# A change to a kernel

A Trainium2 kernel in Tile. Each change is traced through the code before it is run; then its result is given, and at the end why.

## The inputs

From the reference program:

~~~python
D_MODEL = 1024
BATCH = 1
SEQ = 512
DEPTH = 1
GRID_W = 64
CTX_LEN = 256
D_CONV = 1024
CONV_WIDTH = 31
N_HEADS = 8
QK_NOPE = 128
QK_ROPE = 64
V_DIM = 128
Q_LORA = 384
KV_LORA = 256
ROPE_THETA = 10000.0
Q_BLOCK = 128
ATTN_SCALE = (QK_NOPE + QK_ROPE) ** -0.5
D_FF = ((8 * D_MODEL // 3 + 255) // 256) * 256
EPS = 1e-6
_OFF_Q = 2 * D_CONV
_OFF_KV = _OFF_Q + Q_LORA
_OFF_KR = _OFF_KV + KV_LORA
_OFF_GATE = _OFF_KR + QK_ROPE
D_IN = _OFF_GATE + 2 * D_MODEL
kernel_name = "hybrid_conformer_mla_dit_block"
_first_inputs = setup_inputs
_narrow_inputs = setup_inputs
~~~

The reference program's inputs, by name, type and shape:

~~~text
x: float32 [1, 512, 1024]
c: float32 [1, 1024]
ctx: float32 [1, 256, 1024]
c_ctx: float32 [1024]
w_mod: float32 [1, 1024, 6144]
b_mod: float32 [1, 6144]
g_mix: float32 [1, 1024]
g_ffn: float32 [1, 1024]
w_in: float32 [1, 1024, 4800]
g_q: float32 [1, 384]
g_kv: float32 [1, 256]
w_uq: float32 [1, 384, 1536]
w_ukv: float32 [1, 256, 2048]
w_o_mla: float32 [1, 1024, 1024]
w_dw: float32 [1, 31, 1024]
b_dw: float32 [1, 1024]
ln_g: float32 [1, 1024]
ln_b: float32 [1, 1024]
w_pw: float32 [1, 1024, 1024]
w_out: float32 [1, 1024, 1024]
w_13: float32 [1, 1024, 5632]
w_2: float32 [1, 2816, 1024]
g_final: float32 [1024]
~~~

## The kernel

This version passes the check below. Parts that the changes do not touch are left out, as marked.

~~~python
import itertools
from contextlib import ExitStack, contextmanager
import numpy as np
import concourse.bass as bass
import concourse.tile as tile
from concourse import mybir
from concourse._compat import with_exitstack
F32 = mybir.dt.float32
F32R = mybir.dt.float32r
AF = mybir.ActivationFunctionType
ALU = mybir.AluOpType
AX = mybir.AxisListType
ET = mybir.EngineType
PSUM = bass.MemoryType.PSUM
P = 128
D = 1024
KD = D // P
S = 512
C = 256
H = 8
TAPS = 31
PAD = TAPS // 2
FF = 2816
KF = FF // P
EPS = 1e-6
WB = 512
NB0 = 2
NB1 = 7
W_BUFS = 6
MODS = (3, 3, 3)
MCOLS = (2, 4, 7)
UPAD = 544
UW = 520
HW = 258
WARM = (34,)
EARLY = 3
SCALE = (128 + 64) ** -0.5
VEC = {}
_off = 0
for _n, _w in (("cs", 16), ("b_mod", 48), ("g_mix", 8), ("g_ffn", 8), ("g_q", 3), ("g_kv", 2),
               ("b_dw", 8), ("ln_g", 8), ("ln_b", 8), ("g_final", 8)):
    VEC[_n] = (_off, _off + _w)
    _off += _w
NVEC = _off
@with_exitstack
def block_kernel(ctx: ExitStack, tc: tile.TileContext, I, out):
    nc = tc.nc
    pe, act, dve, pool, sp = nc.tensor, nc.scalar, nc.vector, nc.gpsimd, nc.sync
    cp = ctx.enter_context(tc.tile_pool(name="cp", bufs=1))
    wp = ctx.enter_context(tc.tile_pool(name="wp", bufs=3))
    ap = ctx.enter_context(tc.tile_pool(name="ap", bufs=58))
    tp = ctx.enter_context(tc.tile_pool(name="tp", bufs=3))
    sm = ctx.enter_context(tc.tile_pool(name="sm", bufs=4))
    bp = ctx.enter_context(tc.tile_pool(name="bp", bufs=4))
    pp = ctx.enter_context(tc.tile_pool(name="pp", bufs=1, space=PSUM))
    dp = ctx.enter_context(tc.tile_pool(name="dp", bufs=1, space=bass.MemoryType.DRAM))
    spill = [dp.tile([P, S], F32, name=f"spill{i}") for i in range(EARLY)]
    gate_ws = [None] * EARLY
    count = [0]
    def nm(s):
        count[0] += 1
        return f"{s}{count[0]}"
    @contextmanager
    def later(offset):
        tc.cur_priority += offset
        yield
        tc.cur_priority -= offset
    def slot(dt=F32, n=512):
        return ap.tile([P, n], dt, tag="act", name=nm("a"))
    def temp(n=512, dt=F32):
        return tp.tile([P, n], dt, tag="tmp", name=nm("t"))
    def small(n, tag="sm"):
        return sm.tile([P, n], F32, tag=f"{tag}{n}", name=nm("s"))
    def pair():
        return (bp.tile([P, 512], F32R, tag="ph", name=nm("ph"), bufs=3),
                bp.tile([P, 512], F32R, tag="pl", name=nm("pl"), bufs=3))
    def split_scaled(src, hi, lo):
        act.activation(hi, src, AF.Copy, scale=SCALE)
        dve.scalar_tensor_tensor(out=lo, in0=src, scalar=SCALE, in1=hi.bitcast(F32), op0=ALU.mult, op1=ALU.subtract)
    def split(src, hi, lo):
        act.copy(hi, src)
        dve.tensor_tensor(out=lo, in0=src, in1=hi.bitcast(F32), op=ALU.subtract)
    def load_w(src, n=1024):
        raw = wp.tile([P, n], F32, tag="wr", name=nm("wr"))
        sp.dma_start(out=raw, in_=src)
        return raw
    def w_slots(n):
        return tuple([wp.tile([P, WB], F32R, tag=t, name=nm(t), bufs=W_BUFS)[:, 0:min(WB, n - a)] for a in range(0, n, WB)]
                     for t in ("wh", "wl"))
    def wc(tiles, o, n=P):
        return tiles[o // WB][:, o % WB:o % WB + n]
    def w_hi(w, raw):
        for i, h in enumerate(w[0]):
            act.copy(h, raw[:, i * WB:i * WB + h.shape[-1]])
    def w_lo(w, raw, eng=None):
        for i, (h, l) in enumerate(zip(*w)):
            (eng or dve).tensor_tensor(out=l, in0=raw[:, i * WB:i * WB + h.shape[-1]], in1=h.bitcast(F32), op=ALU.subtract)
    def split_w(raw, n=1024, eng=None):
        w = w_slots(n)
        w_hi(w, raw)
        w_lo(w, raw, eng)
        return w
    def wtile(src, n=1024):
        return split_w(load_w(src, n), n)
    def mm3(ps, wh, wl, ah, al, first, last):
        pe.matmul(ps, lhsT=wh, rhs=ah, start=first, stop=False)
        pe.matmul(ps, lhsT=wh, rhs=al, start=False, stop=False)
        pe.matmul(ps, lhsT=wl, rhs=ah, start=False, stop=last)
    def gemm(ps, w, acts, sl=slice(None)):
        wh, wl = w
        n = len(acts)
        for k, (ah, al) in enumerate(acts):
            mm3(ps, wc(wh, k * P), wc(wl, k * P), ah[:, sl], al[:, sl], k == 0, k == n - 1)
    vec = cp.tile([P, NVEC], F32, name="vec")
    sp.dma_start(out=vec, in_=I["vec"])
    cst = cp.tile([P, 1152], F32, name="cst")
    ident, cos_t, sin_t = cst[:, 0:128], cst[:, 128:640], cst[:, 640:1152]
    stackr = cp.tile([P, 512], F32R, name="stackr")
    def v(name, i=None, n=1):
        a, b = VEC[name]
        return vec[:, a:b] if i is None else vec[:, a + i:a + i + n]
    ones = cp.tile([P, P], F32, name="ones")
    dve.memset(ones, 1.0)
    mhalf = cp.tile([P, 4], F32, name="mhalf")
    dve.memset(mhalf, -0.5)
    sc = cp.tile([P, 16], F32, name="sc")
    act.activation(sc, vec[:, 0:16], AF.Silu)
    bm1 = cp.tile([P, 16], F32, name="bm1")
    dve.tensor_scalar(out=bm1[:, 0:8], in0=v("b_mod", 8, 8), scalar1=1.0, scalar2=None, op0=ALU.add)
    dve.tensor_scalar(out=bm1[:, 8:16], in0=v("b_mod", 32, 8), scalar1=1.0, scalar2=None, op0=ALU.add)
    modc = cp.tile([P, 32], F32, name="modc")
    def rstd_cols(ps, n, nb):
        var = small(nb, "var")
        dve.tensor_scalar(out=var, in0=ps, scalar1=1.0 / n, scalar2=EPS, op0=ALU.mult, op1=ALU.add)
        r = small(nb, "rst")
        pool.tensor_tensor(out=r, in0=var, in1=mhalf[:, 0:nb], op=ALU.pow)
        return r
    def spread(r, nb, psp):
        dg = temp(nb * P)
        dve.tensor_tensor(
            out=dg.rearrange("p (b j) -> p b j", b=nb),
            in0=ident.unsqueeze(1).to_broadcast([P, nb, P]),
            in1=r.unsqueeze(2).to_broadcast([P, nb, P]), op=ALU.mult)
        bc = psp(nb * P)
        pe.matmul(bc, lhsT=ones, rhs=dg, start=True, stop=True)
        return bc
    def colsum(ps, sq, nb, first, last):
        for b in range(nb):
            pe.matmul(ps[:, b:b + 1], lhsT=sq[:, b * P:(b + 1) * P], rhs=ones[:, 0:1],
                      start=first and b == 0, stop=last and b == nb - 1)
    def ps_x(n=512):
        return pp.tile([P, 512], F32, tag="x", name=nm("px"), bufs=4)[:, 0:n]
    def ps_s():
        return pp.tile([P, 1024], F32, tag="s", name=nm("ps"), bufs=2)
    hx = [(slot(F32R), slot(F32R)) for _ in range(KD)]
    def wide():
        return bp.tile([P, 768], F32, tag="p", name=nm("p"))
    def mod_steps(c, after, acc):
        acc += [slot(), slot()]
        for kc in range(8):
            for e in range(2):
                md = wide()[:, 0:512]
                dve.tensor_copy(out=md[:, 0:1], in_=after[:, 0:1])
                sp.dma_start(out=md, in_=I["w_mod25"][c, kc, :, e * 512:e * 512 + 512])
                if kc:
                    dve.scalar_tensor_tensor(out=acc[e], in0=md, scalar=sc[:, 2 * kc:2 * kc + 1], in1=acc[e], op0=ALU.mult, op1=ALU.add)
                else:
                    dve.tensor_scalar(out=acc[e], in0=md, scalar1=sc[:, 2 * kc:2 * kc + 1], scalar2=None, op0=ALU.mult)
                yield
    def mod_chunk(c, after):
        acc = []
        pump(mod_steps(c, after, acc), 99)
        return acc
    def mod_cols(c, acc):
        ps = ps_x(8)
        for i in range(8):
            pe.matmul(ps[:, i:i + 1], lhsT=acc[i // 4][:, (i % 4) * P:(i % 4 + 1) * P], rhs=ones[:, 0:1], start=True, stop=True)
        col = modc[:, c * 8:c * 8 + 8]
        dve.tensor_tensor(out=col, in0=ps, in1=bm1[:, 8:16] if c == 2 else v("b_mod", 16 + c * 8, 8), op=ALU.add)
        if c == 0:
            dve.tensor_scalar(out=col, in0=col, scalar1=0.5, scalar2=None, op0=ALU.mult)
        elif c == 2:
            dve.tensor_tensor(out=col, in0=col, in1=v("g_ffn", 0, 8), op=ALU.mult)
    xs, mods, wq, hcs = [], [], [], []
    def md_tile():
        return bp.tile([P, 2 * UW], F32, tag="ur", name=nm("md"), bufs=4)[:, 0:D]
    def row_tile(j):
        t = bp.tile([P, 2 * UPAD], F32, tag="u", name=nm("row"), bufs=2)[:, 0:D]
        sp.dma_start(out=t, in_=I["crow"][:, j * D:j * D + D])
        return t
    def load_md(k):
        t = md_tile()
        sp.dma_start(out=t, in_=I["w_mod1"][k])
        return t
    def load_mod(k):
        t = [slot() for _ in range(2)]
        for j in range(2):
            sp.dma_start(out=t[j], in_=I["w_mod0"][k, :, 512 * j:512 * j + 512])
        mods.append((t, load_md(k)))
        t = wide()[:, 0:384]
        sp.dma_start(out=t, in_=I["w_kv"][k])
        wq.append(t)
    ab = ps_s()
    accx = [ab[:, 0:512], ab[:, 512:1024], ps_x()]
    tiny = ps_x
    def row_dot(md, row, col):
        dve.scalar_tensor_tensor(out=md, in0=md, scalar=1.0, in1=row, op0=ALU.mult, op1=ALU.mult, accum_out=col)
    mod_s = cp.tile([P, 32], F32, name="mod_s")
    def shift_dots(k):
        ps = tiny(2)
        for kc in range(8):
            pe.matmul(ps, lhsT=mods[k][0][kc // 4][:, (kc % 4) * P:(kc % 4 + 1) * P], rhs=sc[:, 2 * kc:2 * kc + 2],
                      start=kc == 0, stop=kc == 7)
        act.copy(mod_s[:, 2 * k:2 * k + 2], ps)
    def scale_dot(k):
        row_dot(mods[k][1], crow, mod_s[:, 16 + k:17 + k])
    def warm(n):
        ps = tiny(P)
        for _ in range(n):
            pe.matmul(ps, lhsT=ones, rhs=ones, start=True, stop=True)
    def shift_scale(k):
        ss = small(2, "ss")
        act.activation(ss[:, 0:1], mod_s[:, 2 * k:2 * k + 1], AF.Identity, bias=v("b_mod", k))
        dve.tensor_scalar(out=ss[:, 1:2], in0=mod_s[:, 16 + k:17 + k], scalar1=bm1[:, k:k + 1], scalar2=v("g_mix", k),
                          op0=ALU.add, op1=ALU.mult)
        return ss
    def pump(it, n):
        for _ in range(n):
            if next(it, it) is it:
                break
    kva, qa, kvac, cw = [], [], [], []
    conv, o_t = [None] * KD, [None] * H
    def mm_steps(ps, w, acts):
        wh, wl = w
        n = len(acts)
        for k, (ah, al) in enumerate(acts):
            a_, b_ = wc(wh, k * P), wc(wl, k * P)
            for i, (l, r) in enumerate(((a_, ah), (a_, al), (b_, ah))):
                pe.matmul(ps, lhsT=l, rhs=r, start=k == 0 and i == 0, stop=k == n - 1 and i == 2)
                yield
    def conv_steps(i, wg=None, wa=None):
        u = bp.tile([P, 2, UPAD], F32R, tag="u", name=nm("u"), bufs=2)
        yield u
        ps = ps_x()
        yield from mm_steps(ps, wg() if wg else wtile(I["w_in"][3 + KD + i]), hx)
        sg = temp()
        act.activation(sg, ps, AF.Tanh, scale=0.5)
        ps = ps_x()
        yield from mm_steps(ps, wa() if wa else wtile(I["w_in"][3 + i]), hx)
        pool.memset(u[:, :, 0:PAD].bitcast(F32), 0.0)
        pool.memset(u[:, :, PAD + S:].bitcast(F32), 0.0)
        dve.scalar_tensor_tensor(out=sg, in0=sg, scalar=1.0, in1=ps, op0=ALU.add, op1=ALU.mult)
        split(sg, u[:, 0, PAD:PAD + S], u[:, 1, PAD:PAD + S])
    def tap_rows(u, g):
        ur = bp.tile([P, 2, UW], F32R, tag="ur", name=nm("ur"), bufs=4)
        for s_ in range(4):
            pool.dma_start(out=ur[32 * s_:32 * s_ + 32].bitcast(F32), in_=u[32 * g:32 * g + 32, :, 8 * s_:8 * s_ + UW].bitcast(F32))
        return ur
    def tap_group(w, ur, g, parts):
        ps = ps_s()
        for q in range(2):
            dst = ps[:, q * 512:q * 512 + HW]
            for m in range(2):
                o = (2 * g + m) * P
                x = 4 * m + HW * q
                mm3(dst, wc(w[0], o), wc(w[1], o), ur[:, 0, x:x + HW], ur[:, 1, x:x + HW], m == 0, m == 1)
        e = bp.tile([P, 2 * HW], F32, tag="e", name=nm("e"), bufs=3)
        act.activation(e.rearrange("p (q n) -> p q n", q=2), ps.rearrange("p (q n) -> p q n", q=2)[:, :, 0:HW], AF.Copy, scale=0.5)
        for j in range(4):
            pool.dma_start(out=parts[j][32 * g:32 * g + 32, :], in_=e[32 * j:32 * j + 32, j:j + S])
    def tap_sum(i, parts):
        a = parts[0]
        conv[i] = a
        dve.scalar_tensor_tensor(out=a, in0=parts[1], scalar=v("b_dw", i), in1=a, op0=ALU.add, op1=ALU.add)
        for t in parts[2:]:
            dve.tensor_tensor(out=a, in0=a, in1=t, op=ALU.add)
    def evac(ps, n=512):
        h, l = slot(F32R), slot(F32R)
        split(ps, h, l)
        return h, l
    vt = {}
    def prep_v(wh, wl, g):
        tiles = []
        for j in range(3):
            ps = ps_x()
            for b in range(2):
                tb = 2 * j + b
                for k in range(2):
                    ah, al = kva[k] if tb < 4 else kvac[k]
                    o = (tb if tb < 4 else tb - 4) * P
                    dst = ps[:, b * 256:(b + 1) * 256]
                    rh, rl = wc(wh, k * 256, 256), wc(wl, k * 256, 256)
                    pe.matmul(dst, lhsT=ah[:, o:o + P], rhs=rh, start=k == 0, stop=False)
                    pe.matmul(dst, lhsT=ah[:, o:o + P], rhs=rl, start=False, stop=False)
                    pe.matmul(dst, lhsT=al[:, o:o + P], rhs=rh, start=False, stop=k == 1)
            tiles.append(evac(ps))
        vt[g] = tiles
    kt = {}
    def prep_kx(wh, wl, base):
        ps = ps_x()
        for k in range(2):
            o = base + k * P
            mm3(ps, wc(wh, o), wc(wl, o), kva[k][0], kva[k][1], k == 0, k == 1)
        return evac(ps)
    def prep_kc(wh, wl, base, h, kx):
        ps = ps_x(C)
        for k in range(2):
            o = base + k * P
            mm3(ps, wc(wh, o), wc(wl, o), kvac[k][0], kvac[k][1], k == 0, k == 1)
        kc = slot(F32R)
        split(ps, kc[:, 0:C], kc[:, C:2 * C])
        kt[h] = (kx, (kc[:, 0:C], kc[:, C:2 * C]))
    qn, qs = {}, {}
    def prep_qn(wh, wl, h):
        ps = ps_x()
        for k in range(3):
            mm3(ps, wc(wh, k * P), wc(wl, k * P), qa[k][0], qa[k][1], k == 0, k == 2)
        qn[h] = slot(F32R), slot(F32R)
        split_scaled(ps, *qn[h])
    def prep_qr(wh, wl):
        ps = ps_x()
        for k in range(3):
            o = 384 + k * P
            mm3(ps, wc(wh, o), wc(wl, o), qa[k][0], qa[k][1], k == 0, k == 2)
        return rope_split(rope_ts(ps))
    def rope_ts(ps):
        ts = []
        for tab in (cos_t, sin_t):
            t = temp()
            dve.tensor_tensor(out=t, in0=ps, in1=tab, op=ALU.mult)
            ts.append(t)
        return ts
    def rope_split(ts):
        o = []
        for t in ts:
            o.append(pair())
            split(t, *o[-1])
        return o
    def rope_sum(ps, terms, e):
        for i, hl in enumerate(terms):
            o = (2 * e + i) * P
            for j, x in enumerate(hl):
                pe.matmul(ps, lhsT=stackr[:, o:o + P], rhs=x, start=i + j == 0, stop=i + j == 2)
    def stack_q(h, terms):
        ps = ps_x()
        rope_sum(ps, terms, h % 2)
        t = slot(F32R)
        act.activation(t, ps, AF.Copy, scale=SCALE)
        dve.scalar_tensor_tensor(out=t[64:128, :], in0=ps[64:128, :], scalar=SCALE, in1=t[64:128, :].bitcast(F32),
                                 op0=ALU.mult, op1=ALU.subtract)
        qs[h] = t
    def prep(h):
        o = h % 2 * D
        n = 640 if o else D
        w = wtile(I["w_uq"][h // 2, :, o:o + n], n)
        if o:
            prep_qn(*w, h)
            kx = prep_kx(*w, n - 256)
            prep_kc(*w, n - 256, h, kx)
            return
        terms = prep_qr(*w)
        prep_qn(*w, h)
        kx = prep_kx(*w, n - 256)
        prep_kc(*w, n - 256, h, kx)
        stack_q(h, terms)
        prep_v(*wtile(I["w_uv"][h // 2], 512), h // 2)
        stack_q(h + 1, terms)
    def scores(h, qb):
        qh, ql = qn[h]
        (kxh, kxl), (kch, kcl) = kt[h]
        s = ps_s()
        q0 = qb * P
        for i, (l, rx_, rc_) in enumerate((
                (qh, kxh, kch), (qh, kxl, kcl), (ql, kxh, kch),
                (qs[h], krh, krc[:, 0:C]), (qs[h], krl, krc[:, C:2 * C]))):
            pe.matmul(s[:, 0:512], lhsT=l[:, q0:q0 + P], rhs=rx_, start=i == 0, stop=i == 4)
            pe.matmul(s[:, 512:768], lhsT=l[:, q0:q0 + P], rhs=rc_, start=i == 0, stop=i == 4)
        nmx = small(1, "nmx")
        dve.reduce_max(nmx, s[:, 0:768], axis=AX.X, negate=True)
        p = wide()
        den = small(1, "den")
        act.activation(p, s[:, 0:768], AF.Exp, bias=nmx, accum_out=den)
        r = small(1, "r")
        dve.reciprocal(r, den)
        act.activation(p, p, AF.Copy, scale=r)
        return p
    def attend(h, ps_, urs):
        g, e = h // 2, h % 2
        po = ps_x()
        w = wtile(I["w_dwx"][h])
        parts = [slot() for _ in range(4)]
        for kb in range(6):
            pt = ps_x()
            for qb in range(4):
                pe.transpose(pt[:, qb * P:(qb + 1) * P], ps_[qb][:, kb * P:(kb + 1) * P], ident)
            ph, pl = pair()
            split(pt, ph, pl)
            vh, vl = vt[g][kb // 2]
            o = (kb % 2) * 256 + e * P
            mm3(po, vh[:, o:o + P], vl[:, o:o + P], ph, pl, kb == 0, kb == 5)
            if 1 <= kb <= 4:
                tap_group(w, urs[kb - 1], kb - 1, parts)
        a = slot()
        act.copy(a, po)
        o_t[h] = a
        return parts
    def gate_steps(i):
        ps = ps_x()
        yield from mm_steps(ps, gate_ws[i], hx)
        t = slot()
        act.activation(t, ps, AF.Tanh, scale=0.5)
        pool.dma_start(out=spill[i], in_=t)
    def gate_w(i, after=None):
        raw = wp.tile([P, D], F32, tag="wr", name=nm("wr"))
        if after is not None:
            act.copy(raw[:, 0:1], after[:, 0:1])
        sp.dma_start(out=raw, in_=I["w_in"][i])
        return split_w(raw)
    def gate(i, after=None, w=None):
        w = w or gate_w(i, after)
        ps = ps_x()
        gemm(ps, w, hx)
        t = slot()
        act.activation(t, ps, AF.Tanh, scale=0.5)
        return t
    sg_mla = [None] * KD
    def gate_mla(i, after=None, w=None):
        sg_mla[i] = gate(19 + KD + i, after, w)
    with tc.manual_schedule(engines={ET.PE, ET.DVE, ET.Activation, ET.Pool, ET.SP}):
        for k in range(KD):
            t = slot()
            sp.dma_start(out=t, in_=I["xT"][:, k, :])
            xs.append(t)
        crow = row_tile(0)
        sp.dma_start(out=ident, in_=I["cst"][:, 0:128])
        for k in range(4):
            load_mod(k)
        ssq = slot()
        for k in range(KD):
            sq = ssq if k == 0 else temp()
            act.activation(sq, xs[k], AF.Square)
            if k:
                dve.tensor_tensor(out=ssq, in0=ssq, in1=sq, op=ALU.add)
        act.activation(crow, crow, AF.Silu)
        warm(WARM[0])
        st = tiny(4)
# ... lines 447 to 455 left out
        for k in range(KD):
# ... lines 457 to 459 left out
            if k == 4:
                WS = [(I["w_qa"][j], D) for j in range(3)] + [(I["w_in"][3 + o], D) for o in (KD, 0, KD + 1, 1)]
                WS += [(I["w_in"][19 + KD - EARLY + i], D) for i in range(EARLY)] + [(I["w_in"][1], D), (I["w_in"][2], D)]
                WS += [(I["w_uq"][0, :, 0:D], D), (I["w_in"][0], D), (I["w_uv"][0], 512)]
                raws, ws, loaded = [load_w(*w_) for w_ in WS[:3]], [], [3]
                sp.dma_start(out=cst[:, 128:1152], in_=I["cst"][:, 128:1152])
                ccrow = row_tile(1)
                mats = slot()
                sp.dma_start(out=mats, in_=I["cst"][:, 1152:1664])
                cs = [slot() for _ in range(4)]
                for j in range(4):
                    sp.dma_start(out=cs[j], in_=I["ctxT"][:, j, :])
                ctxs = [cs[i // 2][:, (i % 2) * C:(i % 2) * C + C] for i in range(KD)]
            hh, hl = hx[k]
            t = temp()
            dve.scalar_tensor_tensor(out=t, in0=xs[k], scalar=ss[:, 1:2], in1=rx if k else bc, op0=ALU.mult, op1=ALU.mult)
            act.activation(hh, t, AF.Identity, bias=ss[:, 0:1])
            if k == 0:
# ... lines 478 to 498 left out
            if k == KD - 1:
                ws.append(split_w(raws.pop(0)))
                raws.append(load_w(*WS[3]))
                loaded[0] = 4
        def squares(srcs, n):
            o = []
            for p_ in srcs:
                sq = slot(n=n)
                act.activation(sq, p_, AF.Square)
                o.append(sq)
            return o
        def added(o):
            for sq in o[1:]:
                dve.tensor_tensor(out=o[0], in0=o[0], in1=sq, op=ALU.add)
            return o[0]
        def diag(r, n):
            dg = slot(n=n)
            dve.tensor_tensor(
                out=dg.rearrange("p (b j) -> p b j", b=n // P),
                in0=ident.unsqueeze(1).to_broadcast([P, n // P, P]),
                in1=r.unsqueeze(2).to_broadcast([P, n // P, P]), op=ALU.mult)
            return dg
        def bcast(dg, n):
            bc = tiny(n)
            pe.matmul(bc, lhsT=ones, rhs=dg, start=True, stop=True)
            o = slot(n=n)
            act.copy(o, bc)
            return o
        def latent_t(srcs, g, bc, dst, n):
            ts = []
            for i, s_ in enumerate(srcs):
                t = slot(n=n)
                dve.scalar_tensor_tensor(out=t, in0=s_, scalar=v(g, i), in1=bc, op0=ALU.mult, op1=ALU.mult)
                act.copy(dst[i][0], t)
                ts.append(t)
            return ts
        def latent_lo(ts, dst):
            for i, t in enumerate(ts):
                dve.tensor_tensor(out=dst[i][1], in0=t, in1=dst[i][0].bitcast(F32), op=ALU.subtract)
# ... lines 538 to 542 left out
        for _ in range(2):
            h_ = slot(F32R)
            kvac.append((h_[:, 0:C], h_[:, C:2 * C]))
        def fill():
            for j in range(3):
                yield from mm_steps(accq[j], ws[j], hx)
            for i in range(2):
                it = conv_steps(i, lambda: ws[3 + 2 * i], lambda: ws[4 + 2 * i])
                us.append(next(it))
                yield from it
            for i in range(EARLY):
                gate_ws[i] = ws[7 + i]
                yield from gate_steps(i)
        def nxt_w(n=1):
            for _ in range(n):
                ws.append(split_w(raws.pop(0), WS[len(ws)][1]))
                if loaded[0] < len(WS):
                    raws.append(load_w(*WS[loaded[0]]))
                    loaded[0] += 1
        def dot():
            k = len(done)
            done.append(k)
            row_dot(mds[k], ccrow, mod_s[:, 24 + k:25 + k])
            if k + 4 < KD:
                mds.append(load_md(k + 4))
        done, us = [], []
        F = fill()
# ... lines 570 to 573 left out
        kq = added(squares(accx[0:2], S))
        pump(F, 9)
        colsum(st_kv, kq, 4, True, True)
        r_kv = rstd_cols(st_kv, 256, 4)
# ... lines 578 to 580 left out
        dg_kv = diag(r_kv, S)
        pump(F, 14)
        bc_kv = bcast(dg_kv, S)
        act.copy(stackr, mats)
        pump(F, 9)
        qq = squares(accq[0:1], S)
        rope_sum(accx[2], tk, 0)
# ... lines 588 to 591 left out
        dve.tensor_tensor(out=krl, in0=accx[2], in1=krh.bitcast(F32), op=ALU.subtract)
        pump(F, 18)
        qq += squares(accq[1:2], S)
        dve.tensor_tensor(out=qq[0], in0=qq[0], in1=qq[1], op=ALU.add)
# ... lines 596 to 598 left out
        dot()
        pump(F, 23)
        qq += squares(accq[2:3], S)
        q2 = slot()
# ... lines 603 to 605 left out
        dot()
        pump(F, 6)
        for i, sq in enumerate(cq):
            colsum(st_c, sq, 2, i == 0, i == KD - 1)
        r_c = rstd_cols(st_c, D, 2)
        dg_c = diag(r_c, C)
        pump(F, 4)
        colsum(st_q, qq[0], 4, True, True)
        r_q = rstd_cols(st_q, 384, 4)
        dot()
        dg_q = diag(r_q, S)
        pump(F, 14)
        bc_q = bcast(dg_q, S)
        tq = latent_t([accq[0], accq[1], q2], "g_q", bc_q, qa, S)
        nxt_w()
        latent_lo(tq, qa)
        dot()
        pump(F, 10)
        rc = bcast(dg_c, C)
        dot()
# ... lines 626 to 628 left out
        dot()
        pump(F, 14)
        ssc = cp.tile([P, 16], F32, name="ssc")
        dve.tensor_tensor(out=ssc[:, 0:8], in0=mod_s[:, 0:16].rearrange("p (k e) -> p k e", e=2)[:, :, 1], in1=v("b_mod", 0, 8), op=ALU.add)
        dve.tensor_tensor(out=ssc[:, 8:16], in0=mod_s[:, 24:32], in1=bm1[:, 0:8], op=ALU.add)
        dve.tensor_tensor(out=ssc[:, 8:16], in0=ssc[:, 8:16], in1=v("g_mix", 0, 8), op=ALU.mult)
        nxt_w()
        pump(F, 24)
        ts = []
        for k in range(KD + 1):
            if k < KD:
                t = temp(C)
                dve.scalar_tensor_tensor(out=t, in0=ctxs[k], scalar=ssc[:, 8 + k:9 + k], in1=rc, op0=ALU.mult, op1=ALU.mult)
                hc = slot(F32R)
                hcs.append((hc[:, 0:C], hc[:, C:2 * C]))
                act.activation(hcs[k][0], t, AF.Identity, bias=ssc[:, k:k + 1])
                ts.append(t)
            if k:
                dve.scalar_tensor_tensor(out=hcs[k - 1][1], in0=ts[k - 1], scalar=ssc[:, k - 1:k], in1=hcs[k - 1][0].bitcast(F32),
# ... lines 648 to 650 left out
            if k:
                pump(F, 6)
        nxt_w()
        pump(F, 12)
        nxt_w()
        pump(F, 12)
        pkv = ps_x()
        gemm(pkv[:, 0:C], ws[10], hcs)
        pump(F, 12)
        gemm(pkv[:, C:2 * C], ws[11], hcs)
        kq = squares([pkv[:, 0:C], pkv[:, C:2 * C]], C)
        nxt_w()
        wu = ws[12]
        kq = added(kq)
        pump(F, 99)
        colsum(st_c2, kq, 2, True, True)
        r_c2 = rstd_cols(st_c2, 256, 2)
        terms = prep_qr(*wu)
        dg_c = diag(r_c2, C)
        nxt_w()
        prep_qn(*wu, 0)
        bc_c = bcast(dg_c, C)
        pkr = ps_x(C)
        gemm(pkr, ws[13], hcs)
        latent_lo(latent_t([pkv[:, 0:C], pkv[:, C:2 * C]], "g_kv", bc_c, kvac, C), kvac)
        nxt_w()
        split(pkr, krc[:, 0:C], krc[:, C:2 * C])
        stack_q(0, terms)
        kx = prep_kx(*wu, 768)
        stack_q(1, terms)
        prep_kc(*wu, 768, 0, kx)
        prep_v(*ws[14], 0)
    parts = None
    for h in range(H):
        urs = [tap_rows(us[h], g) for g in range(4)]
        pr = [scores(h, qb) for qb in range(2)]
        if h < 6:
            it = conv_steps(h + 2)
            us.append(next(it))
            pump(it, 24)
        pr += [scores(h, qb) for qb in range(2, 4)]
        if h < 6:
            pump(it, 99)
        if parts:
            tap_sum(h - 1, parts)
        if h + 1 < H:
            prep(h + 1)
        if h == 6:
            gate_mla(0, o_t[4])
        if h == 7:
            gate_mla(1, o_t[5])
            gate_mla(2, o_t[5])
        parts = attend(h, pr, urs)
    tap_sum(7, parts)
    for i in range(3, KD):
        gate_mla(i, o_t[6])
    if True:
        maccs = [[], [], []]
        mods_it = itertools.chain(*(mod_steps(i, o_t[7], maccs[i]) for i in range(3)))
        tot = slot()
        for i in range(1, KD):
            dve.tensor_tensor(out=tot, in0=conv[0] if i == 1 else tot, in1=conv[i], op=ALU.add)
        sg_conv = [gate(19 + i, o_t[6]) for i in range(2)]
        mean = ps_x()
        pe.matmul(mean, lhsT=ones, rhs=tot, start=True, stop=True)
        ssq = slot()
        for i in range(KD):
            dve.scalar_tensor_tensor(out=conv[i], in0=mean, scalar=-1.0 / D, in1=conv[i], op0=ALU.mult, op1=ALU.add)
            sq = temp() if i else ssq
            act.activation(sq, conv[i], AF.Square)
            if i:
                dve.tensor_tensor(out=ssq, in0=ssq, in1=sq, op=ALU.add)
        for i in range(2, 7 - EARLY):
            sg_conv.append(gate(19 + i, o_t[6]))
            pump(mods_it, MODS[0])
        st = ps_x(4)
        colsum(st, ssq, 4, True, True)
        sg_conv.append(gate(19 + 7 - EARLY, o_t[6]))
        for i in range(EARLY):
            t = slot()
            act.copy(t[:, 0:1], o_t[6][:, 0:1])
            sp.dma_start(out=t, in_=spill[i])
            sg_conv.append(t)
        oa = []
        for h in range(H):
            a, b = slot(F32R), slot(F32R)
            split(o_t[h], a, b)
            oa.append((a, b))
        bc = spread(rstd_cols(st, D, 4), 4, ps_x)
        yc = []
        for i in range(KD):
            dve.tensor_tensor(out=conv[i], in0=conv[i], in1=bc, op=ALU.mult)
            t = temp()
            act.activation(t, conv[i], AF.Silu, bias=v("ln_b", i), scale=v("ln_g", i))
            a, b = slot(F32R), slot(F32R)
            split(t, a, b)
            yc.append((a, b))
        m1 = []
        for i in range(KD):
            w = wtile(I["w_o"][i])
            ps = ps_x()
            gemm(ps, w, oa)
            dve.scalar_tensor_tensor(out=sg_mla[i], in0=sg_mla[i], scalar=1.0, in1=ps, op0=ALU.add, op1=ALU.mult)
            m1.append(sg_mla[i])
            pump(mods_it, MODS[1])
        mg = []
        for i in range(KD):
            w = wtile(I["w_pw"][i])
            ps = ps_x()
            gemm(ps, w, yc)
            t = sg_conv[i]
            dve.scalar_tensor_tensor(out=t, in0=t, scalar=1.0, in1=ps, op0=ALU.add, op1=ALU.mult)
            dve.tensor_tensor(out=t, in0=t, in1=m1[i], op=ALU.add)
            a, b = slot(F32R), slot(F32R)
            split(t, a, b)
            mg.append((a, b))
            pump(mods_it, MODS[2])
            if i in MCOLS:
                mod_cols(MCOLS.index(i), maccs[MCOLS.index(i)])
        HALF = (slice(0, 256), slice(256, 512))
# ... lines 771 to 773 left out
        def out_tile(i, ps, sl, hf):
            dve.scalar_tensor_tensor(out=x2[i][:, sl], in0=ps, scalar=modc[:, i:i + 1], in1=x2[i][:, sl], op0=ALU.mult, op1=ALU.add)
            for q in hf:
                sq = temp(256)
                act.activation(sq, x2[i][:, HALF[q]], AF.Square)
                if i == 0:
                    dve.tensor_copy(out=ssqs[q], in_=sq)
                else:
                    dve.tensor_tensor(out=ssqs[q], in0=ssqs[q], in1=sq, op=ALU.add)
        for i in range(KD):
            t = slot() if i < 5 else bp.tile([P, 2 * UW], F32, tag="ur", name=nm("x2"), bufs=4)[:, 0:S]
            act.copy(t[:, 0:1], m1[0][:, 0:1])
            sp.dma_start(out=t, in_=I["xT"][:, i, :])
            x2.append(t)
        for i in range(5):
            ps = ps_x()
            gemm(ps, wtile(I["w_out"][i]), mg)
            out_tile(i, ps, slice(0, 512), (0, 1))
        wo = {i: wtile(I["w_out"][i]) for i in (5, 6, 7)}
        hx2 = [(slot(F32R), slot(F32R)) for _ in range(KD)]
        gt = []
        def glu(pa, pb):
            a = temp()
            act.activation(a, pa, AF.Silu)
            t = temp()
            dve.tensor_tensor(out=t, in0=pb, in1=a, op=ALU.mult)
            h, l = pair() if len(gt) >= KF - 3 else (slot(F32R), slot(F32R))
            split(t, h, l)
            gt.append((h, l))
        def half(i, q, hooks={}):
            ps = ps_x(256)
            wh, wl = wo[i]
            for k in range(KD):
                if k in hooks:
                    hooks[k]()
                mm3(ps, wc(wh, k * P), wc(wl, k * P), mg[k][0][:, HALF[q]], mg[k][1][:, HALF[q]], k == 0, k == KD - 1)
            return ps
        def half_out(i, q, ps):
            sl = HALF[q]
            dve.scalar_tensor_tensor(out=x2[i][:, sl], in0=ps, scalar=modc[:, i:i + 1], in1=x2[i][:, sl], op0=ALU.mult, op1=ALU.add)
            sq = temp(256)
            act.activation(sq, x2[i][:, sl], AF.Square)
            if i < 7:
                dve.tensor_tensor(out=ssqs[q], in0=ssqs[q], in1=sq, op=ALU.add)
            return sq
        st, bcs, dgs, sq7 = [None, None], [None, None], [None, None], [None, None]
        def n_part(q):
            st[q] = ps_x(2)
            colsum(st[q], ssqs[q], 2, True, False)
        def n_sum(q):
            colsum(st[q], sq7[q], 2, False, True)
        def n_diag(q, r):
            dgs[q] = temp(256)
            dve.tensor_tensor(
                out=dgs[q].rearrange("p (b j) -> p b j", b=2),
                in0=ident.unsqueeze(1).to_broadcast([P, 2, P]),
                in1=r.unsqueeze(2).to_broadcast([P, 2, P]), op=ALU.mult)
        def n_bcast(q):
            bcs[q] = ps_x(256)
            pe.matmul(bcs[q], lhsT=ones, rhs=dgs[q], start=True, stop=True)
        pend = []
        def n_lo():
            if pend:
                q, k, t = pend.pop()
                hh, hl = hx2[k]
                dve.scalar_tensor_tensor(out=hl[:, HALF[q]], in0=t, scalar=modc[:, 8 + k:9 + k], in1=hh[:, HALF[q]].bitcast(F32),
                                         op0=ALU.add, op1=ALU.subtract)
        def n_hx(q, *ks):
            sl = HALF[q]
            for k in ks:
                t = temp(256)
                dve.scalar_tensor_tensor(out=t, in0=x2[k][:, sl], scalar=modc[:, 16 + k:17 + k], in1=bcs[q], op0=ALU.mult, op1=ALU.mult)
                act.activation(hx2[k][0][:, sl], t, AF.Identity, bias=modc[:, 8 + k:9 + k])
                n_lo()
                pend.append((q, k, t))
        def mm_half(ps, w, k, q):
            mm3(ps[:, HALF[q]], wc(w[0], k * P), wc(w[1], k * P), hx2[k][0][:, HALF[q]], hx2[k][1][:, HALF[q]], k == 0, k == KD - 1)
# ... lines 851 to 912 left out
        PARTS = ((0, 8), (8, 16), (16, 22))
        def ff_tile(i, ps, sl, hf):
            dve.scalar_tensor_tensor(out=x2[i][:, sl], in0=ps, scalar=modc[:, 24 + i:25 + i], in1=x2[i][:, sl], op0=ALU.mult, op1=ALU.add)
            for q in hf:
                sq = temp(256)
                act.activation(sq, x2[i][:, HALF[q]], AF.Square)
                if i == 0:
                    dve.tensor_copy(out=ssqs[q], in_=sq)
                else:
                    dve.tensor_tensor(out=ssqs[q], in0=ssqs[q], in1=sq, op=ALU.add)
        def w_2(i):
            return [wtile(I["w_2"][i, :, a * P:b * P], (b - a) * P) for a, b in PARTS]
        def w2_gemm(ps, ws, sl, hooks={}):
            for (a, b), (wh, wl) in zip(PARTS, ws):
                for k in range(a, b):
                    if k in hooks:
                        hooks[k]()
                    o = (k - a) * P
                    mm3(ps, wc(wh, o), wc(wl, o), gt[k][0][:, sl], gt[k][1][:, sl], k == 0, k == KF - 1)
# ... lines 932 to 936 left out
        i = KD - 1
        st, dg, xg = [None, None], [None, None], [slot() for _ in range(KD)]
        def f_part(q):
            st[q] = ps_x(2)
            colsum(st[q], ssqs[q], 2, True, False)
        def f_sum(q, sq):
            colsum(st[q], sq, 2, False, True)
            r = rstd_cols(st[q], D, 2)
            dg[q] = temp(256)
            dve.tensor_tensor(
                out=dg[q].rearrange("p (b j) -> p b j", b=2),
                in0=ident.unsqueeze(1).to_broadcast([P, 2, P]),
                in1=r.unsqueeze(2).to_broadcast([P, 2, P]), op=ALU.mult)
        def f_out(q):
            sl = HALF[q]
            bc = ps_x(256)
            pe.matmul(bc, lhsT=ones, rhs=dg[q], start=True, stop=True)
            for k in range(0, KD, 2):
                t = slot()
                for e in range(2):
                    dve.tensor_tensor(out=t[:, HALF[e]], in0=xg[k + e][:, sl], in1=bc, op=ALU.mult)
                if k < KD - 2:
                    sp.dma_start(out=out[k:k + 2, :, sl].rearrange("k p s -> p k s"), in_=t.rearrange("p (k s) -> p k s", k=2))
                else:
                    for e in range(2):
                        sp.dma_start(out=out[k + e, :, sl], in_=t[:, HALF[e]])
        def f_tile(ps, q):
            sl = HALF[q]
            dve.scalar_tensor_tensor(out=x2[i][:, sl], in0=ps, scalar=modc[:, 24 + i:25 + i], in1=x2[i][:, sl], op0=ALU.mult, op1=ALU.add)
            sq = temp(256)
            act.activation(sq, x2[i][:, sl], AF.Square)
            act.activation(xg[i][:, sl], x2[i][:, sl], AF.Copy, scale=v("g_final", i))
            return sq
        with tc.manual_schedule(engines={ET.PE, ET.DVE, ET.Activation, ET.Pool}):
# ... lines 971 to 973 left out
            for k in range(KD - 1):
                act.activation(xg[k], x2[k], AF.Copy, scale=v("g_final", k))
            ps = ps_x(256)
            w2_gemm(ps, ws, HALF[1], {1: lambda: f_part(0), 4: lambda: f_sum(0, sq), 11: lambda: f_out(0), 18: lambda: f_part(1)})
            f_sum(1, f_tile(ps, 1))
            f_out(1)
def _rope_consts():
    f32 = np.float32
    t = np.arange(S)
    inv = (f32(10000.0) ** (-np.arange(0, 32, 2, dtype=f32) / f32(32))).astype(f32)
    tab = np.zeros((P, 1664), f32)
    for r in range(P):
        pos = (t // 64 if r % 64 < 32 else t % 64).astype(f32)
        ang = (pos * inv[r % 16]).astype(f32)
        tab[r, 128:640] = np.cos(ang)
        tab[r, 640:1152] = np.sin(ang) if r % 32 < 16 else -np.sin(ang)
    tab[:, 0:128] = np.eye(P, dtype=f32)
    i = np.arange(P)
    for e in range(2):
        src = 64 * e + i % 64
        for j, row in enumerate((src, src ^ 16)):
            tab[row, 1152 + (2 * e + j) * P + i] = 1.0
    return tab
def _cols(a):
    a = np.asarray(a).reshape(-1, P)
    return a.T
def _tiles(w):
    k, n = w.shape
    return np.ascontiguousarray(w.reshape(k // P, P, n // P, P).transpose(2, 1, 0, 3)).reshape(n // P, P, k)
def _layout(i):
    i = {n: np.asarray(a) for n, a in i.items()}
    w_in = i["w_in"][0]
    a, g, q, kv, kr, gc, gm = np.split(w_in, [1024, 2048, 2432, 2688, 2752, 3776], axis=1)
    w_kv = np.concatenate([kv, kr, kr], axis=1)
    uq = i["w_uq"][0].reshape(3, P, 4, 2, 192)
    ukv = i["w_ukv"][0].reshape(2, P, H, 2, P)
    qn = uq[..., :P].transpose(3, 2, 1, 0, 4).reshape(2, 4, P, 384)
    qr = uq[..., P:].transpose(2, 1, 0, 3, 4).reshape(4, P, 384)
    uk = ukv[:, :, :, 0].transpose(2, 1, 0, 3).reshape(4, 2, P, 256)
    mod = i["w_mod"][0].reshape(KD, P, 6, KD, P)
    o = {
        "xT": i["x"][0].T.reshape(KD, P, S).transpose(1, 0, 2),
        "ctxT": i["ctx"][0].T.reshape(4, 2, P, C).transpose(2, 0, 1, 3).reshape(P, 4, 2 * C),
        "cst": _rope_consts(),
        "vec": np.concatenate([
            np.stack([_cols(i["c"]), _cols(i["c_ctx"])], axis=2).reshape(P, 16), _cols(i["b_mod"]), _cols(i["g_mix"]), _cols(i["g_ffn"]),
            _cols(i["g_q"]), _cols(i["g_kv"]), _cols(i["b_dw"]), _cols(i["ln_g"]), _cols(i["ln_b"]),
            _cols(i["g_final"])], axis=1),
        "w_dwx": _tap_blocks(i["w_dw"][0]),
        "w_mod0": mod[:, :, 0].transpose(2, 1, 0, 3).reshape(KD, P, D),
        "w_mod1": i["w_mod"][0][:, D:2 * D].T.reshape(KD, P, D),
        "crow": np.broadcast_to(np.concatenate([i["c"].reshape(D), i["c_ctx"].reshape(D)]), (P, 2 * D)),
        "w_mod25": mod[:, :, 2:6].transpose(2, 0, 1, 3, 4).reshape(4, KD, P, D),
        "w_kv": w_kv.reshape(KD, P, 384), "w_qa": _tiles(q),
        "w_in": _tiles(np.concatenate([kr, kr, kv, a, g, gc, gm], axis=1)),
        "w_uq": np.concatenate([qn[0], qr, uk[:, 0], qn[1], uk[:, 1]], axis=2),
        "w_uv": ukv[:, :, :, 1].reshape(2, P, 4, 256).transpose(2, 1, 0, 3).reshape(4, P, 512),
        "w_o": _tiles(i["w_o_mla"][0]),
        "w_pw": _tiles(i["w_pw"][0]),
        "w_out": _tiles(i["w_out"][0]),
        "w_13": _tiles(i["w_13"][0]),
        "w_2": _tiles(i["w_2"][0]),
    }
    return {n: np.ascontiguousarray(x) for n, x in o.items()}
def _tap_blocks(w):
    pad = np.zeros((32, D), np.float32)
    pad[:TAPS] = w
    pad = pad.reshape(4, 2, 4, KD, 4, 32)
    o = np.zeros((KD, 4, 32, 4, 2, 4, 32), np.float32)
    for c in range(32):
        o[:, :, c, :, :, :, c] = pad[..., c].transpose(3, 0, 4, 1, 2)
    return o.reshape(KD, P, D)
SHAPES = {
    "xT": (P, KD, S), "ctxT": (P, 4, 2 * C), "cst": (P, 1664), "vec": (P, NVEC),
    "w_dwx": (KD, P, D), "w_mod0": (KD, P, D), "w_mod1": (KD, P, D), "crow": (P, 2 * D), "w_mod25": (4, KD, P, D), "w_kv": (KD, P, 384), "w_qa": (3, P, D), "w_in": (35, P, D),
    "w_uq": (4, P, 1664), "w_uv": (4, P, 512), "w_o": (KD, P, D), "w_pw": (KD, P, D), "w_out": (KD, P, D),
    "w_13": (2 * KF, P, D), "w_2": (KD, P, FF),
}
def program():
    import concourse.bacc as bacc
    nc = bacc.Bacc("TRN2", target_bir_lowering=False, num_devices=1, dynamic_dma_scratch_size=2048)
    ins = {n: nc.dram_tensor(f"in_{n}_dram", s, F32, kind="ExternalInput").ap() for n, s in SHAPES.items()}
    out = nc.dram_tensor("out_0_dram", (KD, P, S), F32, kind="ExternalOutput").ap()
    with tile.TileContext(nc) as tc:
        block_kernel(tc, ins, out)
    return nc
def kernel(**inputs):
    from concourse.bass_utils import run_bass_kernel_spmd
    arrays = {f"in_{n}_dram": a for n, a in _layout(inputs).items()}
    r = run_bass_kernel_spmd(program(), [arrays], core_ids=[0])
    got = r.results[0]["out_0_dram"]
    return np.ascontiguousarray(got.reshape(D, S).T).reshape(1, S, D)
~~~

## The check

Each version is built for the chip and then run in the instruction-level simulator with its race detector on. The run must end, and the outputs must be finite and agree with the reference within bounds. A version can fail by a data race, a semaphore race, a deadlock, NaN or inf, wrong values, a read of memory that it has not written, or a refusal by the build. The simulator fills memory that was never written with NaN and refuses most reads of bytes that still belong to an earlier tile. Tile gives a tile its slot at its first write; tiles of one tag take their slots in the order in which the code first writes them, while other ready work may be reordered; a deadlock over slots is found when the kernel is built.

## Change 1, to the kernel above

~~~diff
--- before.py
+++ after.py
@@ -34,6 +34,9 @@
 HW = 258
 WARM = (34,)
 EARLY = 3
+DV = (0, 2, 5)
+STAPS, PTAPS, KTAPS = 1, 2, 1
+GATES = {6: (0,), 7: (1, 2)}
 SCALE = (128 + 64) ** -0.5
 VEC = {}
 _off = 0
@@ -112,7 +115,9 @@
         for k, (ah, al) in enumerate(acts):
             mm3(ps, wc(wh, k * P), wc(wl, k * P), ah[:, sl], al[:, sl], k == 0, k == n - 1)
     vec = cp.tile([P, NVEC], F32, name="vec")
+    wd = cp.tile([P, len(DV), 32], F32, name="wd")
     sp.dma_start(out=vec, in_=I["vec"])
+    sp.dma_start(out=wd, in_=I["w_dwc"])
     cst = cp.tile([P, 1152], F32, name="cst")
     ident, cos_t, sin_t = cst[:, 0:128], cst[:, 128:640], cst[:, 640:1152]
     stackr = cp.tile([P, 512], F32R, name="stackr")
@@ -184,8 +189,10 @@
     xs, mods, wq, hcs = [], [], [], []
     def md_tile():
         return bp.tile([P, 2 * UW], F32, tag="ur", name=nm("md"), bufs=4)[:, 0:D]
+    def pads(tag):
+        return bp.tile([P, 2, UPAD], F32R, tag=tag, name=nm(tag), bufs=1)
     def row_tile(j):
-        t = bp.tile([P, 2 * UPAD], F32, tag="u", name=nm("row"), bufs=2)[:, 0:D]
+        t = pads(("u", "y")[j]).bitcast(F32).rearrange("p a b -> p (a b)")[:, 0:D]
         sp.dma_start(out=t, in_=I["crow"][:, j * D:j * D + D])
         return t
     def load_md(k):
@@ -239,7 +246,7 @@
                 pe.matmul(ps, lhsT=l, rhs=r, start=k == 0 and i == 0, stop=k == n - 1 and i == 2)
                 yield
     def conv_steps(i, wg=None, wa=None):
-        u = bp.tile([P, 2, UPAD], F32R, tag="u", name=nm("u"), bufs=2)
+        u = None if i in DV else pads("u")
         yield u
         ps = ps_x()
         yield from mm_steps(ps, wg() if wg else wtile(I["w_in"][3 + KD + i]), hx)
@@ -247,10 +254,37 @@
         act.activation(sg, ps, AF.Tanh, scale=0.5)
         ps = ps_x()
         yield from mm_steps(ps, wa() if wa else wtile(I["w_in"][3 + i]), hx)
+        if i in DV:
+            if not ys:
+                ys.append(pads("y").bitcast(F32))
+            u = ys[0][:, DV.index(i) % 2]
+            if DV.index(i) < 2:
+                pool.memset(u[:, 0:PAD], 0.0)
+                pool.memset(u[:, PAD + S:], 0.0)
+            dve.scalar_tensor_tensor(out=sg, in0=sg, scalar=1.0, in1=ps, op0=ALU.add, op1=ALU.mult)
+            act.activation(u[:, PAD:PAD + S], sg, AF.Copy, scale=0.5)
+            line.append(dve_taps(i, u))
+            return
         pool.memset(u[:, :, 0:PAD].bitcast(F32), 0.0)
         pool.memset(u[:, :, PAD + S:].bitcast(F32), 0.0)
         dve.scalar_tensor_tensor(out=sg, in0=sg, scalar=1.0, in1=ps, op0=ALU.add, op1=ALU.mult)
         split(sg, u[:, 0, PAD:PAD + S], u[:, 1, PAD:PAD + S])
+    ys, line = [], []
+    def dve_taps(i, u):
+        n = DV.index(i)
+        a = slot()
+        conv[i] = a
+        for t in range(TAPS):
+            w = wd[:, n, t:t + 1]
+            if t == 0:
+                dve.tensor_scalar(out=a, in0=u[:, 0:S], scalar1=w, scalar2=v("b_dw", i), op0=ALU.mult, op1=ALU.add)
+            else:
+                dve.scalar_tensor_tensor(out=a, in0=u[:, t:t + S], scalar=w, in1=a, op0=ALU.mult, op1=ALU.add)
+            yield
+    def taps(n):
+        for _ in range(n):
+            while line and next(line[0], line) is line:
+                line.pop(0)
     def tap_rows(u, g):
         ur = bp.tile([P, 2, UW], F32R, tag="ur", name=nm("ur"), bufs=4)
         for s_ in range(4):
@@ -264,7 +298,7 @@
                 o = (2 * g + m) * P
                 x = 4 * m + HW * q
                 mm3(dst, wc(w[0], o), wc(w[1], o), ur[:, 0, x:x + HW], ur[:, 1, x:x + HW], m == 0, m == 1)
-        e = bp.tile([P, 2 * HW], F32, tag="e", name=nm("e"), bufs=3)
+        e = bp.tile([P, 2 * HW], F32, tag="e", name=nm("e"), bufs=2)
         act.activation(e.rearrange("p (q n) -> p q n", q=2), ps.rearrange("p (q n) -> p q n", q=2)[:, :, 0:HW], AF.Copy, scale=0.5)
         for j in range(4):
             pool.dma_start(out=parts[j][32 * g:32 * g + 32, :], in_=e[32 * j:32 * j + 32, j:j + S])
@@ -384,11 +418,12 @@
         dve.reciprocal(r, den)
         act.activation(p, p, AF.Copy, scale=r)
         return p
-    def attend(h, ps_, urs):
+    def attend(h, ps_, i, urs):
         g, e = h // 2, h % 2
         po = ps_x()
-        w = wtile(I["w_dwx"][h])
-        parts = [slot() for _ in range(4)]
+        if urs:
+            w = wtile(I["w_dwx"][i])
+            parts = [slot() for _ in range(4)]
         for kb in range(6):
             pt = ps_x()
             for qb in range(4):
@@ -398,12 +433,13 @@
             vh, vl = vt[g][kb // 2]
             o = (kb % 2) * 256 + e * P
             mm3(po, vh[:, o:o + P], vl[:, o:o + P], ph, pl, kb == 0, kb == 5)
-            if 1 <= kb <= 4:
+            if urs and 1 <= kb <= 4:
                 tap_group(w, urs[kb - 1], kb - 1, parts)
+            taps(KTAPS)
         a = slot()
         act.copy(a, po)
         o_t[h] = a
-        return parts
+        return (i, parts) if urs else None
     def gate_steps(i):
         ps = ps_x()
         yield from mm_steps(ps, gate_ws[i], hx)
@@ -680,29 +716,33 @@
         stack_q(1, terms)
         prep_kc(*wu, 768, 0, kx)
         prep_v(*ws[14], 0)
-    parts = None
+    parts, wait = None, None
+    cur = (1, us[1])
     for h in range(H):
-        urs = [tap_rows(us[h], g) for g in range(4)]
-        pr = [scores(h, qb) for qb in range(2)]
-        if h < 6:
-            it = conv_steps(h + 2)
-            us.append(next(it))
-            pump(it, 24)
-        pr += [scores(h, qb) for qb in range(2, 4)]
-        if h < 6:
-            pump(it, 99)
+        i, u = cur or (None, None)
+        urs = [tap_rows(u, g) for g in range(4)] if cur else None
+        pr = []
+        it = conv_steps(h + 2) if h < 6 else iter(())
+        u = next(it, None)
+        cur = (h + 2, u) if h < 6 and h + 2 not in DV else None
+        for qb in range(4):
+            pr.append(scores(h, qb))
+            taps(STAPS)
+            if qb == 1:
+                pump(it, 24)
+        pump(it, 99)
         if parts:
-            tap_sum(h - 1, parts)
+            tap_sum(*parts)
         if h + 1 < H:
             prep(h + 1)
-        if h == 6:
-            gate_mla(0, o_t[4])
-        if h == 7:
-            gate_mla(1, o_t[5])
-            gate_mla(2, o_t[5])
-        parts = attend(h, pr, urs)
-    tap_sum(7, parts)
-    for i in range(3, KD):
+            taps(PTAPS)
+        for j in GATES.get(h, ()):
+            gate_mla(j, o_t[max(h - 2, 0)] if h > 1 else None)
+        parts = attend(h, pr, i, urs)
+    if parts:
+        tap_sum(*parts)
+    taps(99)
+    for i in range(sum(len(g) for g in GATES.values()), KD):
         gate_mla(i, o_t[6])
     if True:
         maccs = [[], [], []]
@@ -1020,6 +1060,7 @@
             _cols(i["g_q"]), _cols(i["g_kv"]), _cols(i["b_dw"]), _cols(i["ln_g"]), _cols(i["ln_b"]),
             _cols(i["g_final"])], axis=1),
         "w_dwx": _tap_blocks(i["w_dw"][0]),
+        "w_dwc": np.pad(i["w_dw"][0].reshape(TAPS, KD, P)[:, list(DV)].transpose(2, 1, 0), ((0, 0), (0, 0), (0, 1))),
         "w_mod0": mod[:, :, 0].transpose(2, 1, 0, 3).reshape(KD, P, D),
         "w_mod1": i["w_mod"][0][:, D:2 * D].T.reshape(KD, P, D),
         "crow": np.broadcast_to(np.concatenate([i["c"].reshape(D), i["c_ctx"].reshape(D)]), (P, 2 * D)),
@@ -1045,7 +1086,7 @@
     return o.reshape(KD, P, D)
 SHAPES = {
     "xT": (P, KD, S), "ctxT": (P, 4, 2 * C), "cst": (P, 1664), "vec": (P, NVEC),
-    "w_dwx": (KD, P, D), "w_mod0": (KD, P, D), "w_mod1": (KD, P, D), "crow": (P, 2 * D), "w_mod25": (4, KD, P, D), "w_kv": (KD, P, 384), "w_qa": (3, P, D), "w_in": (35, P, D),
+    "w_dwx": (KD, P, D), "w_dwc": (P, len(DV), 32), "w_mod0": (KD, P, D), "w_mod1": (KD, P, D), "crow": (P, 2 * D), "w_mod25": (4, KD, P, D), "w_kv": (KD, P, 384), "w_qa": (3, P, D), "w_in": (35, P, D),
     "w_uq": (4, P, 1664), "w_uv": (4, P, 512), "w_o": (KD, P, D), "w_pw": (KD, P, D), "w_out": (KD, P, D),
     "w_13": (2 * KF, P, D), "w_2": (KD, P, FF),
 }
~~~

### Trace

1. The hunks, in order.
- Constants: `DV = (0, 2, 5)`, tap counts, `GATES`.
- New `wd` [128, 3, 32] fp32 in `cp`, filled by an SP DMA from `w_dwc`.
- `pads(tag)`: [128, 2, 544] F32R, `bufs=1`. `crow` stays in tag "u", `ccrow` moves to the new tag "y".
- `conv_steps`: tag "u" goes from 2 slots to 1, and DV channels take none.
- DV branch: one tile `ys[0]` (tag "y") in two halves, plus `dve_taps`, `taps` and `line`.
- Tag "e" goes from 3 slots to 2.
- `attend` takes `i`, skips the PE taps when `urs` is None, and calls `taps(1)` per `kb`.
- Main loop: `cur` selects the PE channel, and taps are interleaved.
- `_layout` and `SHAPES` gain `w_dwc`.

2. Space. Per partition, "u" 2 × 4352 B becomes "u" 4352 + "y" 4352. "e" gives back 2064 B, or 2080 B if padded to 32 B. `wd` adds 3·32·4 = 384 B. The net is about −1.7 KiB. No PSUM tag changes.

3. Is every channel produced, with the right weights? `fill` runs channels 0 (DV) and 1, so `us = [None, u1]` and `cur = (1, us[1])`.
- h=0: rows of channel 1; conv 2 is DV, so `cur=None`.
- h=1: `urs=None`; `tap_sum(1)`; conv 3.
- h=2: rows of 3; conv 4.
- h=3: rows of 4; `tap_sum(3)`; conv 5 is DV.
- h=4: `urs=None`; `tap_sum(4)`; conv 6.
- h=5: rows of 6; conv 7.
- h=6: rows of 7; `tap_sum(6)`; `next(iter(()), None)` gives None.
- h=7: `tap_sum(7)`; `attend` returns None.

`w_dwx[i]` uses the `i` unpacked at the top of the trip, and `tap_sum(*parts)` receives that `i`. `pump(it, 24)` still covers the first gemm's 8·3 matmuls. The gates are 0 at h=6 with `o_t[4]`, 1 and 2 at h=7 with `o_t[5]`, then `range(3, 8)`, the same calls as before.

4. When do taps run? Each `taps` step advances one tap. An exhausted generator returns the default `line`, is popped, and the next one advances in the same step. Per head there are 4 + 2 + 6 = 12 steps, and h=7 has 10.
- Channel 0 is queued in the prologue: h=0 runs taps 0–11, h=1 taps 12–23, h=2 taps 24–27 in scores, 28–29 after `prep`, and 30 at kb=0.
- Channel 2 is queued at h=0: h=2 kb=1..5 runs taps 0–4, h=3 taps 5–16, h=4 taps 17–28, h=5 taps 29–30.
- Channel 5 is queued at h=3 by `pump(it, 99)`: h=5 runs taps 0–9, h=6 taps 10–21, h=7 taps 22–30.

All finish before `tot` reads `conv`.

5. Does channel 5 overwrite half 0 while channel 0 still reads it? `DV.index(5) % 2 = 0`, so both use half 0. The write `act.activation(u[:, PAD:PAD + S], sg, AF.Copy, scale=0.5)` is traced at h=3, and channel 0's last read was traced at h=2 kb=0. Tile records that write-after-read in program order, so channel 0 sees its own data. Channel 2 uses half 1, written at h=0 and never rewritten.

6. Are all read bytes written? Tap t reads `u[:, t:t+512]`, columns 0..541 of 544. `pool.memset(u[:, 0:PAD])` covers 0..14, ACT covers 15..526, and `pool.memset(u[:, PAD + S:])` covers 527..543. Both halves get their memsets through `DV.index(i) < 2`, and channel 5 inherits half 0's zeros within the same tile. `wd[:, n, t]` with t ≤ 30 is filled by its DMA. `a` is first written by the t=0 `tensor_scalar`. `row_tile` reads 1024 of 1088 columns, all filled by DMA.

7. Values. `w_dw.reshape(31, 8, 128)[:, DV].transpose(2, 1, 0)` gives [p, n, t], padded to 32. The output is a[s] = b + Σ w[t]·u[s+t], with u[15+s] = 0.5·(tanh+1)·ps. The PE path places weight row 8·s_+4m+j against offset 8·s_ + 4m + j, applies 0.5 at `e`, and adds the bias in `tap_sum`. Orientation, the factor 0.5 and the bias agree.

8. Legality. The memsets are Pool writes to SBUF. The tap instructions read fp32 SBUF from partition 0, and both pointer scalars are fp32, meeting the same-dtype rule in the Trainium skill's "VectorE: DVE Perf Modes". In-place `a` overlaps exactly. `ys[0]` and the rows are F32R tiles viewed as F32, and no matmul reads them. The skill's "DMA: Bandwidth & Descriptors" says a float32r destination casts; the `sp.dma_start` target here is the F32 view, so the dtypes match.

9. Can the single "y" slot deadlock? `ccrow` holds it until the last `row_dot(mds[k], ccrow, ...)`. `ys[0]` is first written when `fill` passes yield 72 + 48 = 120, inside a manual schedule with fixed engine order.
- The printed pumps up to the last printed `dot()` total 9+14+9+18+23+6+4+14+10 = 107.
- Six `dot()` calls are printed and eight are needed for `mod_s[:, 24:32]`, so the rest lie in omitted lines.
- Lines 570–573, 578–580, 588–591, 596–598, 603–605 and 626–628 are left out, and their pumps cannot be counted.

In the earlier code the two "u" slots went to `crow` and `ccrow`, then u0 and u1, so `ccrow`'s successor was u1 at yield 168. The change moves that to yield 120.

10. Following the early case. If hidden pumps add 14 or more, the Pool memset, the `sg` op on DVE and the ACT copy are traced before the last dots.
- The memset waits for `ccrow`'s release, and the ACT copy into `ys[0]` waits too.
- The remaining dots need `mds` (SP loads, "ur" slots freed by earlier dots) and earlier DVE work.
- A cycle needs a DVE instruction ahead of the last dot that depends on ACT or Pool work queued behind the blocked ones.
- `rstd_cols`' Pool `pow` calls come at printed counts 9, 79 and 83.

The printed `nxt_w` calls give a bound. `ws[5]` is needed at yield 120, immediately after the DV branch. The printed `nxt_w` calls produce `ws` up to index 14. Counting back from `wu = ws[12]`, the call after `latent_t(... "g_q")` makes an entry near index 5 or 6, which permits but does not force an early yield 120. The printed count reaches 121 only in the `pump(F, 14)` after the last dot, and that order frees the slot first.

11. The single "u" slot. `crow`'s readers end in the k loop, before u1's memsets. Each later u is first written at `pump(it, 99)`, after the previous u's `tap_rows` DMAs were traced. Those DMAs need "ur" slots, which the last `row_dot` calls release at h=0 and an earlier `attend`'s matmuls after that, and those matmuls need no later u. "e" with 2 slots is freed by four Pool DMAs into `parts`, which need "act" slots.

12. "act" pressure (58 slots). `conv[0]` is taken at h=0 instead of four parts, `parts` vanish at h=1, 4 and 7, and accumulators 2 and 5 start at h=2 and h=5. The live count at each head is no higher than before. `f_out` is untouched.

13. Weighing. No printed line gives a certain fault. The riskiest new access is channel 5's rewrite of half 0, closed by channel 0's tap 30 being traced at h=2 kb=0, ahead of h=3's `pump(it, 99)`. The remaining possibility is a slot deadlock on "y" through omitted pumps, followed by a build objection to the F32R views. The forecast is a pass.

Verdict before the run: it passes the check (chance of passing: 66 in 100).

### Result

The version passed the check. It also gave the right result on a Trainium2 chip.

## Why change 1 passed

A near version deadlocked:

~~~text
DeadlockException: Deadlock detected!
Tile a848_3673 (needed by I-3675, InstTensorCopy from kernel.py::84) is waiting for a slot of tag 'act' of pool 'ap' (bufs=57); all of that tag's slots are held by a10_106, a11_107, a12_108, a133_560, a134_561, a135_562, a136_563, a137_564, a138_565, a139_566, a13_109, a140_567, a141_568, a142_569, a143_570, a144_571, a145_572, a146_573, a147_574, a14_110, a15_111, a16_112, a1_97, a2_98, a338_1429, a386_1625, a3_99, a416_1783, a4_100, a506_2167, a564_2405, a576_2453, a595_2564, a5_101, a659_2837, a660_2838, a662_2854, a663_2855, a665_2871, a666_2872, a675_2896, a6_102, a705_3054, a759_3300, a7 [cut]
[cut]
~~~

From that version to this one:

~~~diff
--- before.py
+++ after.py
@@ -37,5 +37,5 @@
 DV = (0, 2, 5)
 STAPS, PTAPS, KTAPS = 1, 2, 1
-GATES = {4: (0,), 6: (1,), 7: (2, 3)}
+GATES = {6: (0,), 7: (1, 2)}
 SCALE = (128 + 64) ** -0.5
 VEC = {}
@@ -52,5 +52,5 @@
     cp = ctx.enter_context(tc.tile_pool(name="cp", bufs=1))
     wp = ctx.enter_context(tc.tile_pool(name="wp", bufs=3))
-    ap = ctx.enter_context(tc.tile_pool(name="ap", bufs=57))
+    ap = ctx.enter_context(tc.tile_pool(name="ap", bufs=58))
     tp = ctx.enter_context(tc.tile_pool(name="tp", bufs=3))
     sm = ctx.enter_context(tc.tile_pool(name="sm", bufs=4))
@@ -299,5 +299,5 @@
                 x = 4 * m + HW * q
                 mm3(dst, wc(w[0], o), wc(w[1], o), ur[:, 0, x:x + HW], ur[:, 1, x:x + HW], m == 0, m == 1)
-        e = bp.tile([P, 2 * HW], F32, tag="e", name=nm("e"), bufs=3)
+        e = bp.tile([P, 2 * HW], F32, tag="e", name=nm("e"), bufs=2)
         act.activation(e.rearrange("p (q n) -> p q n", q=2), ps.rearrange("p (q n) -> p q n", q=2)[:, :, 0:HW], AF.Copy, scale=0.5)
         for j in range(4):
~~~

The tightest resource is tag "act" of pool `ap`. The rule comes from the check and the message: a tile needs a free slot of its tag at its first write, and a cycle over slots is found at build.

The near version had `bufs=57`. Its message shows tile `a848_3673` waiting for an "act" slot while all slots are held.

Its `GATES` also traced more gates inside the head loop. Each `gate` result `t = slot()` lives until the `w_o`/`w_pw` merge. The near version opened one at h=4 and four by the end of h=7. This version opens none before h=6 and three by the end of h=7, as the original kernel did. The message does not name the head, but its tile names do. `kernel.py::84` is `act.copy(hi, src)` in `split`. Counting the `nm` calls makes `a705` `o_t[3]`, `a759` the gate opened at h=4, and `a848` the high half of the second `evac` of `prep_v` inside `prep(6)`, traced at h=5. Of the four gates only that one is open there, and it holds one of the 57 slots. Which of the two lines suffices alone is not run.

This version keeps `bufs=58` and moves `GATES` back to the old schedule. The change's own load also fits: `dve_taps` takes one `slot()` per DV channel, and `attend` drops its four `parts` at h=1, 4 and 7.

The reuse of half 0 of `ys[0]` holds by code order. Channel 0's tap 30 is traced at h=2, before channel 5's `act.activation(u[:, PAD:PAD + S], ...)` at h=3. The chip run also gave the right result.

The trace in hindsight. The forecast was right. Steps 3 and 5 decided it: the gate calls were unchanged, and half 0 is rewritten after its last read. Step 12 touched the real limit, "act" slots, but asserted it without a count and ranked it below "y". Its claim is also false. `conv[0]` at h=0 comes on top of channel 1's four `parts`, not instead of them, and at `prep(6)` in h=5 six `conv` tiles are live where the original had five.

Step 10 is right that `ws[5]` is needed at yield 120: `fill` takes it after 72 + 24 + 24 = 120 yields. Its "near index 5 or 6" is borne out. Seven printed `nxt_w()` calls, counting from the one after `latent_t(... "g_q")`, end at `ws[14]`, and the left-out lines after it hold three further calls, so that one makes `ws[5]`.

Steps 9 and 10 rested on left-out lines. The result settles the "y" deadlock and the F32R-view doubt.

To carry over. When a change moves the first write of long-lived tiles earlier, or resizes a nearly full pool tag, count that tag's live tiles at the peak against `bufs`. When one buffer half is reused by a lazily pumped generator, count its steps to confirm the last read is traced before the rewrite.
